# A change to a kernel

A Trainium2 kernel in Tile for eight cores. Each change is traced through the code before it is run; then its result is given, and at the end why.

## The inputs

From the reference program:

~~~python
D_MODEL = 1024
BATCH = 1
SEQ = 512
DEPTH = 1
GDN_HEADS = 8
GDN_DK = 128
GDN_DV = 128
GDN_CONV = 4
GDN_CHUNK = 64
FOX_HEADS = 8
FOX_DH = 128
FOX_BLOCK = 128
D_FF = 4 * D_MODEL
EPS = 1e-6
GDN_QK_W = GDN_HEADS * GDN_DK
GDN_V_W = GDN_HEADS * GDN_DV
FOX_W = FOX_HEADS * FOX_DH
IN_SPLITS = (GDN_QK_W, GDN_QK_W, GDN_V_W, GDN_V_W, GDN_HEADS, GDN_HEADS,
             FOX_W, FOX_W, FOX_W, FOX_HEADS, D_MODEL, D_MODEL)
N_IN = sum(IN_SPLITS)
kernel_name = "hybrid_gdn_fox_gated_merge_block"
_drawn_inputs = setup_float32
def setup_float32(seed: int = 0) -> dict:
    key = jax.random.key(0)
    ks = jax.random.split(key, 20)
    f32 = jnp.float32
    def nrm(k, shape, fan_in):
        return jax.random.normal(k, shape, f32) * (fan_in ** -0.5)
    def gain(k, shape):
        return 1.0 + 0.02 * jax.random.normal(k, shape, f32)
    dt = jnp.exp(jax.random.uniform(ks[5], (DEPTH, GDN_HEADS), f32,
                                    minval=float(np.log(1e-3)), maxval=float(np.log(1e-1))))
    return {
        "x": jax.random.normal(ks[0], (BATCH, SEQ, D_MODEL), f32),
        "norm_mix_g": gain(ks[1], (DEPTH, D_MODEL)),
        "w_in": nrm(ks[2], (DEPTH, D_MODEL, N_IN), D_MODEL),
        "gdn_conv_w": nrm(ks[3], (DEPTH, GDN_CONV, 2 * GDN_QK_W + GDN_V_W), GDN_CONV),
        "gdn_a_log": jnp.log(jax.random.uniform(ks[4], (DEPTH, GDN_HEADS), f32, minval=1.0, maxval=16.0)),
        "gdn_dt_bias": dt + jnp.log(-jnp.expm1(-dt)),
        "gdn_norm_g": gain(ks[6], (DEPTH, GDN_DV)),
        "fox_q_norm_g": gain(ks[7], (DEPTH, FOX_DH)),
        "fox_k_norm_g": gain(ks[8], (DEPTH, FOX_DH)),
        "fox_f_bias": jax.random.uniform(ks[9], (DEPTH, FOX_HEADS), f32, minval=2.0, maxval=6.0),
        "w_proj_gdn": nrm(ks[10], (DEPTH, GDN_V_W, D_MODEL), GDN_V_W),
        "w_proj_fox": nrm(ks[11], (DEPTH, FOX_W, D_MODEL), FOX_W),
        "w_out": nrm(ks[12], (DEPTH, D_MODEL, D_MODEL), D_MODEL),
        "norm_mlp_g": gain(ks[13], (DEPTH, D_MODEL)),
        "w_up": nrm(ks[14], (DEPTH, D_MODEL, D_FF), D_MODEL),
        "w_down": nrm(ks[15], (DEPTH, D_FF, D_MODEL), D_FF),
    }
def setup_float32(seed=0):
    import zlib
    import numpy as np
    out = dict(_drawn_inputs(seed))
    spreads = {}
    factors = {'norm_mix_g': 4.378,
     'gdn_norm_g': 8.0,
     'fox_q_norm_g': 8.0,
     'fox_k_norm_g': 8.0,
     'norm_mlp_g': 12.158}
    for name, (base, spread) in spreads.items():
        noise = np.random.default_rng([zlib.crc32(name.encode()), seed]).standard_normal(out[name].shape)
        drawn = base * np.exp(spread * noise) if base else spread * noise
        out[name] = __import__('jax').numpy.asarray(drawn.astype(out[name].dtype))
    for name, factor in factors.items():
        out[name] = (out[name] * factor).astype(out[name].dtype)
    return out
def setup_inputs():
    return {k: jnp.asarray(v).astype(jnp.bfloat16) for k, v in setup_float32(0).items()}
~~~

## The kernel

This version passes the check below. Parts that the changes do not touch are left out, as marked.

~~~python
import numpy as np
import ml_dtypes
import concourse.bass as bass
import concourse.tile as tile
from concourse import mybir
from concourse.libnrt import PhysicalAddress, get_dma_mask_from_physical, logical_to_physical_core_id
BF = mybir.dt.bfloat16
F32 = mybir.dt.float32
ALU = mybir.AluOpType
AF = mybir.ActivationFunctionType
AX = mybir.AxisListType
EPS = 1e-6
EIGHT = ("core_a", "core_b", "hbm")
GROUPS = [list(range(8))]
NEG = -1e30
def input_shard_spec():
    return {
        "gdn_a_log": (None, EIGHT),
        "gdn_dt_bias": (None, EIGHT),
        "fox_f_bias": (None, EIGHT),
        "w_proj_gdn": (None, None, "hbm"),
        "w_proj_fox": (None, None, "hbm"),
        "w_up": (None, None, "hbm"),
        "w_down": (None, None, "hbm"),
    }
def _consts():
    s = np.arange(128)[:, None]
    c = np.arange(128)[None, :]
    eye = np.eye(128, dtype=np.float32)
    ones = np.ones((128, 128), np.float32)
    parts = [eye, ones, np.where(s > c, NEG, 0.0), np.where(c > s, 1e30, 0.0)]
    for b in (1, 2, 4, 8, 16, 32, 64):
        parts.append(((s // (2 * b) == c // (2 * b)) & ((s // b) % 2 == 0) & ((c // b) % 2 == 1)).astype(np.float32))
    cb = np.concatenate(parts, axis=1).astype(ml_dtypes.bfloat16)
    return np.ascontiguousarray(cb)
def kernel(tc, ins, outs):
    nc = tc.nc
    V, S, P, T = nc.vector, nc.scalar, nc.gpsimd, nc.tensor
# ... lines 39 to 42 left out
    def wcols(off):
        return w_in[0, :, bass.ds(pid * 128 + off, 128)].rearrange("(k p) c -> p k c", p=128)
    with tc.sbuf_pool(name="sb", bufs=1) as pool, tc.psum_pool(name="ps", bufs=1) as pp:
        def sb(shape, dt, name, tag=None, bufs=1):
            if tag is None:
                return pool.tile(shape, dt, name=name)
            return pool.tile(shape, dt, name=name, tag=tag, bufs=bufs)
        def bank(tag, bufs):
            def f(dt=F32):
                shape = [128, 512] if dt == F32 else [128, 8, 128]
                return pp.tile(shape, dt, name="p_" + tag, tag=tag, bufs=bufs)
            return f
        class OrderedPE:
            prev = None
            on = False
            def chain(self, i):
                if self.on:
                    if self.prev is not None:
                        tc.add_manual_dep(i.ins, self.prev.name, mybir.DependencyInfo(mybir.DependencyClass.NoSync, mybir.DependencyReason.DATA), reason="pe order")
                    self.prev = i.ins
                return i
            def matmul(self, *a, **k):
                return self.chain(nc.tensor.matmul(*a, **k))
            def transpose(self, *a, **k):
                return self.chain(nc.tensor.transpose(*a, **k))
        T = OrderedPE()
        PJ, GD, FX, TN = bank("pj", 2), bank("gd", 3), bank("fx", 2), bank("tn", 1)
# ... lines 70 to 75 left out
        onef = sb([128, 128], F32, "onef")
# ... lines 77 to 104 left out
        def load_w(n, off):
            nonlocal wi
            if n != "gb":
                wt[n] = wta[:, wi]
                wi += 1
            return sy.dma_start(out=wt[n][:, :, :], in_=wcols(off))
        load_w("k", 1024)
        sy.dma_start(out=wab[:], in_=kp(w_in[0, :, 4096:4112]))
# ... lines 113 to 118 left out
        for i, n in enumerate(("gdn_dt_bias", "fox_f_bias", "gdn_a_log")):
            P.dma_start(out=hs[:, i:i + 1], in_=ins[n][0:1, 0:1].to_broadcast([128, 1]))
        P.dma_start(out=vec[16:17, :], in_=ins["fox_q_norm_g"][:, :])
        P.dma_start(out=vec[17:18, :], in_=ins["fox_k_norm_g"][:, :])
# ... lines 123 to 128 left out
        for n, off in (("fk", 5136), ("fq", 4112), ("fv", 6160), ("z", 3072), ("ga", 7192), ("gb", 8216)):
            lastw.append(load_w(n, off))
        eye = cb[:, 0:128]
        oneb = cb[:, 128:256]
        negm = cb[:, 256:384]
        negt = cb[:, 384:512]
        def lmask(i):
            return cb[:, 512 + 128 * i:640 + 128 * i]
        dstG = [sb([128, 8, 128], BF, f"dstG{i}") for i in range(2)]
        dstB = sb([128, 8, 128], BF, "dstB")
# ... lines 139 to 162 left out
        def a2a(dst, src, sem):
            inc = cc.remote_dma_broadcast_einops(dst, src, remote_sem=sem, rearrange="R p S f -> S p R f")
            cc.wait_inc(sem, inc, acquire=[dst])
        def ev(h, o, i):
            return S.activation(o, i, AF.Copy) if h else V.tensor_copy(o, i)
        with tc.collective(replica_groups=GROUPS, shared_outs=[dstG[0][:], dstG[1][:], dstB[:], dstA[:], mP[:]], sems=6) as cc:
            pw_ = FX()
# ... lines 170 to 172 left out
            def keep_warm(n):
                pw = FX()
                for i in range(n):
                    T.matmul(pw[:], zero[:, 0:128], zero[:], start=(i == 0), stop=(i == n - 1))
# ... lines 177 to 183 left out
            def sq_a(t):
                S.activation(sqj[:, 0:512], xr[:, t, 0:512], AF.Square, scale=1.0 / 32, accum_out=xs[:, 0, t:t + 1])
            def sq_v(t):
                return V.scalar_tensor_tensor(sqj2[:, 0:512], xr[:, t, 512:1024], 1.0 / 1024, xr[:, t, 512:1024], op0=ALU.mult, op1=ALU.mult, accum_out=xs[:, 1, t:t + 1])
            rxi = []
            def root(ts2):
                rxi.append(V.scalar_tensor_tensor(rx[:, ts2], xs[:, 0, ts2], EPS, xs[:, 1, ts2], op0=ALU.add, op1=ALU.add))
                return P.tensor_tensor(rx[:, ts2], rx[:, ts2], nhp[:, 0:2], op=ALU.pow)
            for t in range(4):
                sq_a(t)
# ... lines 194 to 198 left out
            def after(f):
                nonlocal behind
                with tc.issue_after(behind.ins):
                    behind = f()
            def diag(t):
                after(lambda: V.tensor_scalar(dgx[:, t, :], eye, rx[:, t:t + 1], None, op0=ALU.mult))
            diag(0)
            diag(1)
# ... lines 207 to 209 left out
            pv = TN()
            T.matmul(pv[:, 0:8], vec[0:8, :], eye[0:8, 0:8], start=True, stop=True)
            after(lambda: V.tensor_copy(mixg[:], pv[:, 0:8]))
            def turn(px_, tt, kk):
                for k2 in range(2):
                    k = 2 * kk + k2
                    for t2 in range(2):
                        T.matmul(px_[:, k2 * 256 + t2 * 128:k2 * 256 + t2 * 128 + 128], xr[:, 2 * tt + t2, k * 128:(k + 1) * 128], dgx[:, 2 * tt + t2, :], start=True, stop=True)
            def evac(px_, tt, kk):
                nonlocal last_uT
                tsl = slice(tt * 256, tt * 256 + 256)
                if kk % 2 == 0:
                    after(lambda: V.tensor_tensor(uT[:, 2 * kk:2 * kk + 2, tsl], px_[:].rearrange("p (k t) -> p k t", k=2),
                                                  mixg[:, 2 * kk:2 * kk + 2].unsqueeze(2).to_broadcast([128, 2, 256]), op=ALU.mult))
                    last_uT = behind
                else:
                    for k2 in range(2):
                        S.activation(uT[:, 2 * kk + k2, tsl], px_[:, k2 * 256:k2 * 256 + 256], AF.Copy, scale=mixg[:, 2 * kk + k2:2 * kk + k2 + 1])
            last_uT = None
            for kk in range(4):
                px_ = PJ() if kk < 2 else GD()
                turn(px_, 0, kk)
                if kk == 2:
# ... lines 233 to 236 left out
            for kk in range(4):
                px_ = (GD, FX, PJ, PJ)[kk]()
                turn(px_, 1, kk)
                evac(px_, 1, kk)
            pks = []
            def khalf(h):
                pk = FX()
                pks.append(pk)
                for k in (0, 1, 4, 5, 2, 3, 6, 7):
                    T.matmul(pk[:, 0:256], wt["k"][:, k, :], uT[:, k, 256 * h:256 * h + 256], start=(k == 0), stop=(k == 7))
# ... lines 247 to 253 left out
            def late(out, in_):
                ld = sy.dma_start(out=out, in_=in_)
                tc.add_manual_dep(ld.ins, chain[-3].ins.name, mybir.DependencyInfo(mybir.DependencyClass.Sync, mybir.DependencyReason.DATA), reason="pace")
                chain.append(ld)
# ... lines 258 to 264 left out
            def load_up(c):
                for u, roff in enumerate(sides):
                    late(wu[:, 4 * u:4 * u + 4, c * 512:(c + 1) * 512], kp(ins["w_up"][0, bass.ds(roff, 512), c * 512:(c + 1) * 512]))
# ... lines 268 to 270 left out
            def load_down(u):
                for k in range(0, 16, 4):
                    late(wd[u][:, k:k + 4, :], kp(ins["w_down"][0, bass.ds(dsides[u] + k * 128, 512), :]))
            tn0 = TN()
            pv2 = GD()[:, 0:32]
            wc = sb([128, 8, 3], BF, "wc")
            wab4 = wab[:].rearrange("p k (u h) -> p k u h", u=2)
            with tc.issue_after(last_pow.ins):
                P.tensor_copy(wc[:, :, 0:2], wab4[:, :, :, bass.ds(pg, 1)].rearrange("p k u h -> p k (u h)"))
                P.tensor_copy(wc[:, :, 2:3], wff[:, :, bass.ds(pg, 1)])
            T.matmul(pv2, vec[0:32, :], eye[0:32, 0:32], start=True, stop=True)
            vt = sb([128, 32], F32, "vt")
            V.tensor_copy(vt[:], pv2)
# ... lines 284 to 299 left out
            for i in range(4, 8):
                V.tensor_scalar(dg[:, i, :], eye, hcw[:, i:i + 1], None, op0=ALU.mult)
            with tc.issue_after(last_pow.ins):
                for i in (0, 1, 2, 3, 8, 9, 10, 11):
                    dgp = P.tensor_scalar(dg[:, i, :], eye, hcw[:, i:i + 1], None, op0=ALU.mult)
            with tc.issue_after(dgp.ins):
                xflat = xr[:].rearrange("p t d -> p (t d)")
# ... lines 307 to 310 left out
            hl_ins = {}
            def split(src, n, name):
                hl = sb([128, 2, n], BF, "hl" + name)
                V.tensor_copy(hl[:, 0, :], src)
                hl_ins[name] = V.tensor_tensor(hl[:, 1, :], src, hl[:, 0, :], op=ALU.subtract)
                return hl
            trib = sb([128, 128], BF, "trib")
            def col_bc(out, hl, t, rhs, start, stop):
                for u in range(2):
                    T.matmul(out, hl[:, u, t:t + 1].to_broadcast([128, 128]), rhs, start=(start and u == 0), stop=(stop and u == 1))
            def proj(pj, n, ks):
                for k in ks:
                    T.matmul(pj[:], wt[n][:, k, :], uT[:, k, :], start=(k == 0), stop=(k == 7))
            def proj_tok(pj, n, t):
                for k in range(8):
                    T.matmul(pj[:, t * 128:(t + 1) * 128], uT[:, k, t * 128:(t + 1) * 128], wt[n][:, k, :], start=(k == 0), stop=(k == 7))
            ch, pads, th_ins, ch_ins, pad_ins = {}, {}, {}, {}, {}
            def pad_of(n, pj, pe):
                pads[n] = sb([128, 515], BF, "pad" + n, "pad", 2)
                with tc.issue_after(ch_ins["k"].ins):
                    V.memset(pads[n][:, 0:3], 0.0)
                pad_ins[n] = ev(pe, pads[n][:, 3:515], pj[:])
            def conv(pc, ci, n, taps):
                for i in taps:
                    T.matmul(pc[:], dg[:, ci * 4 + i, :], pads[n][:, i:i + 512], start=(i == 0), stop=(i == 3))
            def silu(pc, n):
                th = sb([128, 512], BF, "th" + n, "th", 2)
                th_ins[n] = S.activation(th[:], pc[:], AF.Tanh)
                ch[n] = sb([128, 512], BF, "c" + n)
                for sl in ([slice(0, 512)] if n == "k" else [slice(0, 256), slice(256, 512)]):
                    ch_ins[n] = V.scalar_tensor_tensor(ch[n][:, sl], th[:, sl], 1.0, pc[:, sl], op0=ALU.add, op1=ALU.mult)
            def tok_sums(sq, lo):
                for t in range(4):
                    T.matmul(tn0[:, lo + t:lo + t + 1], sq[:, t * 128:(t + 1) * 128], oneb[:, 0:1], start=True, stop=True)
            def abf(ts_):
                for t in ts_:
                    for k in range(8):
                        T.matmul(tn0[:, t * 3:t * 3 + 3], uT[:, k, t * 128:(t + 1) * 128], wc[:, k, :], start=(k == 0), stop=(k == 7))
            pads["k"] = sb([128, 515], BF, "padk", "pad", 2)
            V.memset(pads["k"][:, 0:3], 0.0)
            def khalf_pad(h):
                khalf(h)
                V.tensor_copy(pads["k"][:, 3 + 256 * h:259 + 256 * h], pks[h][:, 0:256])
            abf((0, 1))
            khalf_pad(0)
            abf((2, 3))
            xx = sb([128, 2, 4], F32, "xx")
            pav = tn0[:, 0:12].rearrange("p (t u) -> p u t", u=3)
            V.tensor_scalar(xx[:, 0, :], pav[:, 0, :], hsf[:, 0:1], None, op0=ALU.add)
            V.tensor_scalar(xx[:, 1, :], pav[:, 2, :], hsf[:, 1:2], -1.0, op0=ALU.add, op1=ALU.mult)
            bb = sb([128, 4], F32, "bb")
            bb_i = V.tensor_copy(bb[:], pav[:, 1, :])
            with tc.issue_after(bb_i.ins):
                V.tensor_scalar(trib[:], negm, 0.0, None, op0=ALU.is_ge)
                V.tensor_scalar(trif[:], negm, 0.0, None, op0=ALU.is_ge)
            spx = sb([128, 2, 4], F32, "spx")
            sp_ins = S.activation(spx[:], xx[:], AF.Softplus)
            gg = sb([128, 4], F32, "gg")
            gg_i = V.tensor_scalar(gg[:], spx[:, 0, :], ea[:, 0:1], -1.0, op0=ALU.mult, op1=ALU.mult)
            hlg = split(gg[:], 4, "g")
            pre = sb([128, 8], F32, "pre")
            beta = sb([128, 4], F32, "beta")
            khalf_pad(1)
            kT = ch["k"] = sb([128, 512], BF, "ck")
            thk = sb([128, 512], BF, "thk", "th", 2)
            sqk = sb([128, 512], BF, "sqk", "sqs", 2)
            pG = tn0[:, 16:28]
            def kconv(h):
                sl = slice(256 * h, 256 * h + 256)
                pc = GD()[:, 0:256]
                for i in range(4):
                    T.matmul(pc, dg[:, 4 + i, :], pads["k"][:, 256 * h + i:256 * h + i + 256], start=(i == 0), stop=(i == 3))
                th_ins["k"] = S.activation(thk[:, sl], pc, AF.Tanh)
                ch_ins["k"] = V.scalar_tensor_tensor(kT[:, sl], thk[:, sl], 1.0, pc, op0=ALU.add, op1=ALU.mult)
            kconv(0)
            nG_after = ch_ins["k"]
            kconv(1)
            T.matmul(pG[:, 0:4], trif[:], gg[:], start=True, stop=True)
            T.matmul(pG[:, 8:12], onef[:], gg[:], start=True, stop=True)
            with tc.issue_after(ch_ins["k"].ins):
                for h in range(2):
                    sl = slice(256 * h, 256 * h + 256)
                    V.tensor_tensor(sqk[:, sl], kT[:, sl], kT[:, sl], op=ALU.mult)
            pq = PJ()
            with tc.issue_after(th_ins["k"].ins):
                S.activation(beta[:], bb[:], AF.Tanh, scale=0.5)
            with tc.issue_after(ch_ins["k"].ins):
                V.tensor_scalar(beta[:], beta[:], -0.5, -0.5, op0=ALU.mult, op1=ALU.add)
            nG = sb([128, 4], F32, "nG")
            with tc.issue_after(nG_after.ins):
                V.tensor_scalar(nG[:], pG[:, 0:4], -1.0, None, op0=ALU.mult)
            pge = FX()
            for t in range(4):
                col_bc(pge[:, t * 128:(t + 1) * 128], hlg, t, trib[:], True, False)
                T.matmul(pge[:, t * 128:(t + 1) * 128], eye, negm, start=False, stop=True)
            E = sb([128, 4, 128], BF, "E")
            for t in range(4):
                E_ins = S.activation(E[:, t, :], pge[:, t * 128:(t + 1) * 128], AF.Exp, bias=nG[:, t:t + 1])
            pkk = GD()
            for t in range(4):
                sl = slice(t * 128, (t + 1) * 128)
                T.matmul(pkk[:, sl], kT[:, sl], kT[:, sl], start=True, stop=True)
            tok_sums(sqk, 32)
            proj(pq, "q", range(0, 8))
            pv_ = PJ()
            sske = sb([128, 4], F32, "sske")
            V.tensor_scalar(sske[:], tn0[:, 32:36], EPS, None, op0=ALU.add)
            rk2 = sb([128, 4], F32, "rk2")
            V.reciprocal(rk2[:], sske[:])
            br = sb([128, 4], F32, "br")
            nbr = sb([128, 4], F32, "nbr")
            y_ins = V.tensor_tensor(nbr[:], rk2[:], beta[:], op=ALU.mult)
            irk = sb([128, 4], F32, "irk")
            Un = sb([128, 4, 128], BF, "Un")
            Ult = sb([128, 7, 4, 128], BF, "Ult", "Ult")
            Ul = [Ult[:, i] for i in range(7)]
            eye4 = eye.unsqueeze(1).to_broadcast([128, 2, 128])
            Yf = sb([128, 4, 128], BF, "Yf")
            YY = [None, None]
            XX = [None, None]
            def mask_level(eng, i, h):
                return eng.tensor_tensor(Ul[i][:, 2 * h:2 * h + 2, :], Un[:, 2 * h:2 * h + 2, :], lmask(i).unsqueeze(1).to_broadcast([128, 2, 128]), op=ALU.mult)
            def u_tile(t):
                with tc.issue_after(y_ins.ins):
                    return V.scalar_tensor_tensor(Un[:, t, :], pkk[:, t * 128:(t + 1) * 128], nbr[:, t:t + 1], E[:, t, :], op0=ALU.mult, op1=ALU.mult)
            def first(h):
                px = GD()
                for t in range(2):
                    T.matmul(px[:, t * 128:(t + 1) * 128], Ul[0][:, 2 * h + t, :], eye, start=True, stop=False)
                    T.matmul(px[:, t * 128:(t + 1) * 128], eye, eye, start=False, stop=True)
                XX[h] = sb([128, 2, 128], BF, f"X0{h}", f"X{h}", 2)
                return ev(1, XX[h][:], px[:, 0:256])
            for t in range(3):
                y_ins = u_tile(t)
            with tc.issue_after(y_ins.ins):
                y_ins = mask_level(V, 0, 0)
            y_ins = u_tile(3)
            with tc.issue_after(y_ins.ins):
                y_ins = mask_level(V, 0, 1)
            for h in range(2):
                YY[h] = sb([128, 2, 128], BF, f"Y0{h}", f"Y{h}", 2)
                with tc.issue_after(y_ins.ins):
                    y_ins = V.tensor_tensor(YY[h][:], Ul[0][:, 2 * h:2 * h + 2, :], eye4, op=ALU.add)
            proj(pv_, "v", (0,))
            first(0)
            proj(pv_, "v", (1, 2))
            x_i = first(1)
            with tc.issue_after(x_i.ins):
                pad_of("q", pq, 1)
            with tc.issue_after(y_ins.ins):
                V.tensor_scalar(br[:], nbr[:], -1.0, None, op0=ALU.mult)
            with tc.issue_after(y_ins.ins):
                mask_level(V, 1, 1)
            mk = mask_level(P, 1, 0)
            for i in range(2, 7):
                for h in range(2):
                    with tc.issue_after(mk.ins):
                        mk = mask_level(P, i, h)
                if i == 3:
                    with tc.issue_after(mk.ins):
                        mk = P.tensor_tensor(irk[:], sske[:], hp[:], op=ALU.pow)
            proj(pv_, "v", (3, 4, 5, 6, 7))
            pad_of("v", pv_, 1)
            V.memset(pre[:, 0:1], 0.0)
            V.tensor_copy(pre[:, 1:2], spx[:, 1, 0:1])
            V.tensor_tensor(pre[:, 2:3], spx[:, 1, 0:1], spx[:, 1, 1:2], op=ALU.add)
            V.tensor_tensor(pre[:, 3:4], pre[:, 2:3], spx[:, 1, 2:3], op=ALU.add)
            V.tensor_copy(pre[:, 4:8], spx[:, 1, :])
            hlp = split(pre[:], 8, "p")
            G = sb([128, 4], F32, "G")
            V.tensor_copy(G[:], pG[:, 0:4])
            eG = sb([128, 4], F32, "eG")
            S.activation(eG[:], pG[:, 0:4], AF.Exp)
            decl = sb([128, 4], F32, "decl")
            S.activation(decl[:], pG[:, 8:12], AF.Exp)
            dG = sb([128, 4], F32, "dG")
            with tc.issue_after(y_ins.ins):
                V.tensor_tensor(dG[:], pG[:, 8:12], G[:], op=ALU.subtract)
            S.activation(dG[:], dG[:], AF.Exp)
            eGb = sb([128, 512], BF, "eGb")
            brd = sb([128, 4], F32, "brd")
            V.tensor_tensor(brd[:], br[:], dG[:], op=ALU.mult)
            neG = sb([128, 4], F32, "neG")
            with tc.issue_after(y_ins.ins):
                V.tensor_scalar(neG[:], eG[:], -1.0, None, op0=ALU.mult)
            srcG = [sb([128, 8, 128], BF, f"srcG{i}") for i in range(2)]
            srcB = sb([128, 8, 128], BF, "srcB")
            srcA = sb([128, 8, 128], BF, "srcA")
            at = sb([128, 4, 128], BF, "at")
            kt = sb([128, 4, 128], BF, "kt")
            ke = sb([128, 4, 128], BF, "ke")
            vt2 = sb([128, 4, 128], BF, "vt2")
            qd = sb([128, 512], BF, "qd")
            eq = sb([128, 4], F32, "eq")
            fv = sb([128, 4, 128], BF, "fv")
            ncms = {}
            rrn = sb([128, 4], F32, "rrn")
            sz = sb([128, 4, 128], BF, "sz")
            pn_i = {}
            fx, fsq, frr, fraw = {}, {}, {}, {}
            def filler():
                qT = None
                def stats(n, lo):
                    tok_sums(fsq[n], lo)
                    ms = sb([128, 4], F32, "ms" + n)
                    V.tensor_scalar(ms[:], tn0[:, lo:lo + 4], 1.0 / 128, EPS, op0=ALU.mult, op1=ALU.add)
                    frr[n] = sb([128, 4], F32, "rr" + n)
                    holder["pow" + n] = P.tensor_tensor(frr[n][:], ms[:], nhp[:], op=ALU.pow)
                    if n == "fq":
                        nms = sb([128, 4], F32, "nms")
                        V.tensor_scalar(nms[:], ms[:], -1.0, None, op0=ALU.mult)
                        P.tensor_tensor(rrn[:], nms[:], frr[n][:], op=ALU.mult)
                def rsplit(n, mark):
                    with tc.issue_after(holder[mark].ins):
                        frr[n] = split(frr[n][:], 4, n)
                        holder["hl" + n] = hl_ins[n]
                def normed(n, mark, bank_=None):
                    pb = (bank_ or FX)()
                    for t in range(4):
                        col_bc(pb[:, t * 128:(t + 1) * 128], frr[n], t, eye, True, True)
                    fx[n] = sb([128, 512], BF, "n" + n)
                    def fin(h, mark=mark):
                        sl = slice(256 * h, 256 * h + 256)
                        with tc.issue_after(holder[mark].ins):
                            holder["nfk"] = V.tensor_tensor(fx[n][:, sl], fraw[n][:, sl], pb[:, sl], op=ALU.mult)
                    return fin
                def zproj():
                    pz = PJ()
                    for t in range(4):
                        proj_tok(pz, "z", t)
                        if t < 3:
                            yield
                    tz = sb([128, 512], BF, "tz", "th", 2)
                    S.activation(tz[:], pz[:], AF.Tanh, scale=0.5)
                    holder["z"] = (tz, pz)
                    yield
                def zgate():
                    tz, pz = holder["z"]
                    with tc.issue_after(holder["sc"].ins):
                        for h in range(2):
                            sl = slice(256 * h, 256 * h + 256)
                            V.scalar_tensor_tensor(sz[:, 2 * h:2 * h + 2, :], tz[:, sl].rearrange("p (t c) -> p t c", t=2), 1.0, pz[:, sl].rearrange("p (t c) -> p t c", t=2), op0=ALU.add, op1=ALU.mult)
                pns = {}
                def fox_a(t):
                    n = (t + 1) * 128
                    psc = FX()
                    T.matmul(psc[:, 0:n], fraw["fq"][:, t * 128:n], fx["fk"][:, 0:n], start=True, stop=False)
                    T.matmul(psc[:, t * 128:n], eye, negt, start=False, stop=True)
                    sc = sb([128, 512], F32, f"sc{t}", "sc", 2)
                    mx = sb([128, 1], F32, f"mx{t}")
                    with tc.issue_after(holder["at"].ins):
                        holder["sc"] = V.tensor_tensor_reduce(sc[:, 0:n], psc[:, 0:n], ncms[t][:, 0:n], frr["fq"][:, t:t + 1], 3e38, ALU.add, ALU.min, mx[:])
                    pr = sb([128, 512], BF, f"pr{t}", "pr", 2)
                    rs = sb([128, 1], F32, f"rs{t}")
                    S.activation(pr[:, 0:n], sc[:, 0:n], AF.Exp, bias=mx[:, 0:1], scale=-1.0, accum_out=rs[:])
                    ri = sb([128, 1], F32, f"ri{t}")
                    V.reciprocal(ri[:], rs[:])
# ... lines 568 to 570 left out
                def fox_b1(t):
                    ptp = (GD if t == 1 else PJ)(BF)
                    for j in range(t + 1):
                        T.transpose(ptp[:, j, :], pns[t][:, j * 128:(j + 1) * 128], eye)
                    pTs[t] = sb([128, 4, 128], BF, f"pT{t}", "raw", 2)
                    with tc.issue_after((holder["sc"] if t == 3 else pn_i[t]).ins):
                        holder[f"pT{t}"] = ev(0, pTs[t][:, 0:t + 1, :], ptp[:, 0:t + 1, :])
                def fox_b2(t):
                    pob = FX()
                    for j in range(t + 1):
                        T.matmul(pob[:, 0:128], fv[:, j, :], pTs[t][:, j, :], start=(j == 0), stop=(j == t))
                    S.activation(srcB[:, 2 * t:2 * t + 2, :], pob[:, 0:128].unsqueeze(1).to_broadcast([128, 2, 128]), AF.Copy)
                def convs(ci, n):
                    pc = PJ()
                    conv(pc, ci, n, (0, 1))
                    yield
                    conv(pc, ci, n, (2, 3))
                    silu(pc, n)
                    yield
                def foxproj(n):
                    pj = PJ()
                    for k in range(0, 8, 2):
                        proj(pj, n, (k, k + 1))
                        if k < 6:
                            yield
                    fraw[n] = sb([128, 512], BF, "raw" + n, "raw", 2)
                    fsq[n] = sb([128, 512], BF, "sqf" + n, "sqs", 2)
                    fi = S.activation(fsq[n][:], pj[:], AF.Square)
                    with tc.issue_after(fi.ins):
                        if n == "fq":
                            S.activation(fraw[n][:], pj[:], AF.Copy, scale=gqk[:, 0:1])
                        else:
                            S.activation(fraw[n][:], pj[:], AF.Copy)
                    yield
                pg1 = PJ()
                for t in range(4):
                    col_bc(pg1[:, t * 128:(t + 1) * 128], hlg, t, trib[:], True, True)
                S.activation(eGb[:], pg1[:], AF.Exp)
                yield
                yield from convs(2, "v")
                yield from convs(0, "q")
                qT = ch["q"]
                ptk = GD(BF)
                for t in range(4):
                    T.transpose(ptk[:, t, :], kT[:, t * 128:(t + 1) * 128], eye)
                for t in range(4):
                    T.transpose(ptk[:, 4 + t, :], ch["v"][:, t * 128:(t + 1) * 128], eye)
                yield
                def vt2_of(t):
                    with tc.issue_after(holder["amark"].ins):
                        S.activation(vt2[:, t, :], ptk[:, 4 + t, :], AF.Copy, scale=irk[:, t:t + 1])
                with tc.issue_after(holder["xm"].ins):
                    V.tensor_copy(kt[:], ptk[:, 0:4, :])
                for t in range(4):
                    ke_i = P.tensor_scalar(ke[:, t, :], kt[:, t, :], neG[:, t:t + 1], None, op0=ALU.mult)
                vt2_of(0)
                vt2_of(1)
                fk_ = foxproj("fk")
                next(fk_)
                yield
                next(fk_)
                yield
                next(fk_)
                vt2_of(2)
                vt2_of(3)
                yield
                next(fk_)
                with tc.issue_after(ke_i.ins):
                    qd_i = P.tensor_tensor(qd[:], qT[:], eGb[:], op=ALU.mult)
                yield
                fq_ = foxproj("fq")
                next(fq_)
                yield
                next(fq_)
                stats("fk", 48)
                with tc.issue_after(holder["powfk"].ins):
                    P.tensor_scalar(eye2[:], eye, 2.0, None, op0=ALU.mult)
                yield
                next(fq_)
                yield
                next(fq_)
                rsplit("fk", "mark")
                sqq = sb([128, 512], BF, "sqq", "sqs", 2)
                S.activation(sqq[:], qT[:], AF.Square)
                yield
                gz = zproj()
                next(gz)
                yield
                next(gz)
                stats("fq", 56)
                yield
                nfk = normed("fk", "vB")
                nfk(0)
                pcm = FX()
                def cum(t):
                    sl = slice(t * 128, (t + 1) * 128)
                    col_bc(pcm[:, sl], hlp[:, :, 4:8], t, trib[:], True, t == 0)
                    if t:
                        col_bc(pcm[:, sl], hlp[:, :, 0:4], t, oneb, False, True)
                cum(0)
                yield
                nfk(1, "mark")
                cum(1)
                pqk = PJ()
                for t in range(4):
                    sl = slice(t * 128, (t + 1) * 128)
                    T.matmul(pqk[:, sl], kT[:, sl], qT[:, sl], start=True, stop=True)
                tok_sums(sqq, 40)
                yield
                cum(2)
                cum(3)
                for t in (3, 2, 1, 0):
                    n = (t + 1) * 128
                    ncms[t] = sb([128, n], F32, f"ncm{t}")
                    S.activation(ncms[t][:], pcm[:, 0:n], AF.Copy, scale=rrn[:, t:t + 1])
                with tc.issue_after(holder["nfk"].ins):
                    V.tensor_scalar(eq[:], tn0[:, 40:44], EPS, EPS * 128.0, op0=ALU.add, op1=ALU.mult)
                    for h in range(2):
                        holder["at"] = V.tensor_tensor(at[:, 2 * h:2 * h + 2, :], pqk[:, 256 * h:256 * h + 256].rearrange("p (t c) -> p t c", t=2), E[:, 2 * h:2 * h + 2, :], op=ALU.mult)
                next(gz)
                yield
                fox_a(3)
                next(gz)
                out_a(0)
                out_a(1)
                yield
                pj = TN()
                proj_tok(pj, "fv", 0)
                fox_a(2)
# ... lines 700 to 735 left out
            def transposed():
                pt = TN(BF)
                for t in range(4):
                    T.transpose(pt[:, t, :], oas[t][:], eye)
                return pt
            def gate(gi, n):
                pj = PJ()
                for k in range(0, 8, 2):
                    proj(pj, n, (k, k + 1))
                    if k < 6:
                        yield
                sg = srcG[gi]
                S.activation(sg[:, 0::2, :], pj[:].rearrange("p (q t) -> p q t", q=4), AF.Tanh, scale=0.5)
                holder["srcG"] = V.tensor_copy(sg[:, 1::2, :], sg[:, 0::2, :])
                yield
# ... lines 751 to 753 left out
            def fill(n=1):
                for _ in range(n):
                    if not done and next(fill_it, done) is done:
                        done.append(1)
            for i in range(1, 7):
                Ws = []
                for h in range(2):
                    pw = GD()
                    for t in range(2):
                        T.matmul(pw[:, t * 128:(t + 1) * 128], Ul[i][:, 2 * h + t, :], XX[h][:, t, :], start=True, stop=True)
                    W = sb([128, 2, 128], BF, f"W{i}{h}", f"W{h}", 2)
                    holder["mark"] = V.tensor_tensor(W[:], pw[:, 0:256].rearrange("p (t c) -> p t c", t=2), eye4, op=ALU.add)
                    Ws.append(W)
                fill(1)
                for h in range(2):
                    W, Y = Ws[h], YY[h]
# ... lines 770 to 775 left out
                    if i < 6:
                        XX[h] = sb([128, 2, 128], BF, f"X{i}{h}", f"X{h}", 2)
                        xi = ev(h, XX[h][:], py[:, 256:512])
                        if h == 0:
                            holder["xm"] = xi
                        YY[h] = sb([128, 2, 128], BF, f"Y{i}{h}", f"Y{h}", 2)
                        holder["amark"] = ev(1, YY[h][:], py[:, 0:256])
                    else:
                        holder["Yf%d" % h] = ev(h, Yf[:, 2 * h:2 * h + 2, :], py[:, 0:256])
                fill(1)
            Y = Yf
# ... lines 787 to 789 left out
            for t in range(4):
                T.matmul(pxk[:, t * 128:(t + 1) * 128], ke[:, t, :], Y[:, t, :], start=True, stop=True)
            ev(1, nXk[:, 0:2, :], pxk[:, 0:256])
            ev(1, nXk[:, 2:4, :], pxk[:, 256:512])
            oss = sb([128, 4], F32, "oss")
            fo = sb([128, 4], F32, "fo")
            oas = {}
            pos = {}
            def out_a(t):
                po = pos[t] = GD()
                T.matmul(po[:, 0:128], at[:, t, :], vAs[t][:], start=True, stop=(t == 0))
                if t:
                    T.matmul(po[:, 0:128], qd[:, t * 128:(t + 1) * 128], Sbs[t][:], start=False, stop=True)
                osq = sb([128, 128], BF, f"osq{t}", "osq", 2)
                S.activation(osq[:], po[:, 0:128], AF.Square, scale=128 ** -0.5, accum_out=oss[:, t:t + 1])
                P.tensor_tensor(fo[:, t:t + 1], oss[:, t:t + 1], eq[:, t:t + 1], op=ALU.add)
                P.tensor_tensor(fo[:, t:t + 1], fo[:, t:t + 1], nhp[:, 0:1], op=ALU.pow)
            def out_b(t):
                oas[t] = sb([128, 128], BF, f"oa{t}")
                with tc.issue_after(pn_i[(3, 1, 1, 0)[t]].ins):
                    V.scalar_tensor_tensor(oas[t][:], pos[t][:, 0:128], fo[:, t:t + 1], sz[:, t, :], op0=ALU.mult, op1=ALU.mult)
            Sf = Sb = None
            vAs, Sbs = [], [None]
            for t in range(4):
                pv_ = GD()
                T.matmul(pv_[:, 0:128], Y[:, t, :], vt2[:, t, :], start=True, stop=(t == 0))
                if t:
                    T.matmul(pv_[:, 0:128], nXk[:, t, :], Sb[:], start=False, stop=True)
                if t < 3:
                    vB = sb([128, 128], BF, f"vB{t}", "vB", 2)
# ... lines 820 to 824 left out
                if t < 3:
# ... lines 826 to 832 left out
                    else:
                        V.scalar_tensor_tensor(nSb[:], Sf[:], decl[:, t:t + 1], pS[:, 0:128], op0=ALU.mult, op1=ALU.add)
                        holder["mark"] = V.scalar_tensor_tensor(nSf[:], Sf[:], decl[:, t:t + 1], pS[:, 0:128], op0=ALU.mult, op1=ALU.add)
                    Sf, Sb = nSf, nSb
                    Sbs.append(Sb)
# ... lines 838 to 855 left out
            tc.add_manual_dep(chain[n0].ins, holder["srcG"].ins.name, mybir.DependencyInfo(mybir.DependencyClass.Sync, mybir.DependencyReason.DATA), reason="behind the exchange")
            ph = [GD(), GD()]
            for m in range(8):
                T.matmul(ph[m // 4][:, (m % 4) * 128:(m % 4 + 1) * 128], xo[:, m * 128:(m + 1) * 128], eye2[:], start=(m % 4 == 0), stop=False, skip_group_check=True)
            hv = nc.vector.partition_id() & 1
            hoff = nc.s_assert_within(hv, 0, 1) * 4
            pst_ = sb([128, 3, 4, 128], BF, "pst_", "uT")
            mO, tb, ta = pst_[:, 0], pst_[:, 1], pst_[:, 2]
            pyb = PJ()
            for m in range(4):
                for r in range(8):
                    T.matmul(pyb[:, m * 128:(m + 1) * 128], wpb[:, r, m * 128:(m + 1) * 128], dstB[:, r, :], start=(r == 0), stop=(r == 7))
            mi = V.scalar_tensor_tensor(tb[:], dstG[1][:, bass.ds(hoff, 4), :], 1.0, pyb[:].rearrange("p (m t) -> p m t", m=4), op0=ALU.add, op1=ALU.mult)
            pya = [PJ(), FX()]
            for mh, lo, hi in ((0, 0, 2), (1, 2, 4)):
                n = hi - lo
# ... lines 872 to 874 left out
                with tc.issue_after(mi.ins):
                    V.scalar_tensor_tensor(ta[:, lo:hi, :], dstG[0][:, bass.ds(hoff + lo, n), :], 1.0, pya[mh][:, 0:n * 128].rearrange("p (m t) -> p m t", m=n), op0=ALU.add, op1=ALU.mult)
                mi = V.tensor_tensor(mO[:, lo:hi, :], ta[:, lo:hi, :], tb[:, lo:hi, :], op=ALU.add)
            p2p(lambda r: [(mP[:, 2 * i:2 * i + 2, :], mO[:, 2 * i:2 * i + 2, :], cc.sems[4 + i], mP[:, 2 * i:2 * i + 2, :]) for i in range(2)], lambda r: r ^ 1, 16)
            for rr_, src in ((0, mO), (4, mP)):
                steps = [(r, m) for r in range(2) for m in range(8)]
                steps += [(r, m) for m in range(8) for r in (2, 3)] if rr_ else [(r, m) for r in (2, 3) for m in range(8)]
                for r, m in steps:
                    o_ = ph[m // 4][:, (m % 4) * 128:(m % 4 + 1) * 128]
                    last_wo = T.matmul(o_, wo[:, rr_ + r, m * 128:(m + 1) * 128], src[:, r, :], start=False,
                                       stop=(rr_ == 4 and r == 3 and m % 4 == 3), skip_group_check=True)
                    if rr_ == 4 and r == 0 and m == 0:
                        wd[1] = sb([128, 16, 512], BF, "wd1", "wta")
# ... lines 888 to 890 left out
                        tc.add_manual_dep(chain[n0].ins, last_wo.ins.name, mybir.DependencyInfo(mybir.DependencyClass.Sync, mybir.DependencyReason.DATA), reason="behind the exchange")
            hg = sb([128, 8, 128], BF, "hg", "Ult")
            for m in range(0, 8, 2):
                V.tensor_tensor(hg[:, m:m + 2, :], ph[m // 4][:, (m % 4) * 128:(m % 4) * 128 + 256].rearrange("p (m t) -> p m t", m=2),
                                hmg[:, m:m + 2].unsqueeze(2).to_broadcast([128, 2, 128]), op=ALU.mult)
            hT = sb([128, 4, 128], BF, "hT", "sqj")
            sqh = sb([128, 8, 128], BF, "sqh", "sqj2")
# ... lines 898 to 901 left out
        with tc.collective(replica_groups=GROUPS, shared_outs=[actP[:]] + [e_[:] for e_ in every], sems=8) as cc:
            act = sb([128, 16, 128], BF, "act", "dgt")
            for c in range(4):
                pu = PJ()
                for k in range(8):
                    for m in range(4):
                        T.matmul(pu[:, m * 128:(m + 1) * 128], wu[:, k, (c * 4 + m) * 128:(c * 4 + m + 1) * 128], hg[:, k, :], start=(k == 0 and m == 0), stop=(k == 7 and m == 3), skip_group_check=True)
                ru = sb([128, 4, 128], BF, f"ru{c}", "pr", 2)
                S.activation(ru[:], pu[:], AF.Relu)
                V.tensor_tensor(act[:, c * 4:c * 4 + 4, :], ru[:], ru[:], op=ALU.mult)
                if c == 1:
                    pst = TN()
                    for m in range(8):
                        T.matmul(pst[:, 0:1], sqh[:, m, :], oneb[:, 0:1], start=(m == 0), stop=(m == 7))
                    rme = sb([128, 1], F32, "rme")
                    V.tensor_scalar(rme[:], pst[:, 0:1], 1.0 / 1024, EPS, op0=ALU.mult, op1=ALU.add)
                    r2 = sb([128, 1], F32, "r2")
                    V.reciprocal(r2[:], rme[:])
                    pht = GD(BF)
                    for m in range(4):
                        T.transpose(pht[:, m, :], hT[:, m, :], eye)
                    hf = sb([128, 512], BF, "hf", "raw", 2)
                    S.activation(hf[:], pht[:, 0:4, :].rearrange("p m t -> p (m t)"), AF.Copy)
            csl = [slice(4 * c, 4 * c + 4) for c in range(4)]
            p2p(lambda r: [(actP[:, c_, :], act[:, c_, :], cc.sems[i], actP[:, c_, :]) for i, c_ in enumerate(csl)], lambda r: r ^ 1, 16)
            part = sb([128, 512], BF, "part", "pn", 2)
            pds = [FX(), FX(), PJ(), PJ()]
            for src, w_, last in ((act, wd[0], False), (actP, wd[1], True)):
                for ks in ([range(16)] if last else [range(12), range(12, 16)]):
                    for n in range(4):
                        for k in ks:
                            T.matmul(pds[n][:, 0:128], src[:, k, :], w_[:, k, n * 128:(n + 1) * 128], start=(k == 0 and not last), stop=(k == 15 and last))
            for n in range(4):
                cs = slice(n * 128, (n + 1) * 128)
                V.scalar_tensor_tensor(part[:, cs], pds[n][:, 0:128], r2[:, 0:1], hf[:, cs], op0=ALU.mult, op1=ALU.add)
            def piece(n):
                return every[n // 2][:, :, (n % 2) * 128:(n % 2) * 128 + 128]
# ... lines 939 to 944 left out
~~~

## The check

Each version is built for the chip and then run in the instruction-level simulator with its race detector on. The run must end, and the outputs must be finite and agree with the reference within bounds. A version can fail by a data race, a semaphore race, a deadlock, NaN or inf, wrong values, a read of memory that it has not written, or a refusal by the build. The simulator fills memory that was never written with NaN and refuses most reads of bytes that still belong to an earlier tile. Tile gives a tile its slot at its first write; tiles of one tag take their slots in the order in which the code first writes them, while other ready work may be reordered; a deadlock over slots is found when the kernel is built. The race detector takes semaphore waits and drains, with what follows from them, as order. Queue order serves between TensorE's matmuls and transposes, except in the row-tile case below; on another engine it does not order a compute instruction's write after an earlier compute instruction's read, whatever the distance. It also counts as data races, when nothing orders them, two engines on one PSUM bank and 32-partition quadrant, reads included; two matmuls from different row tiles of one tiling mode into one bank and quadrant; and two Pool instructions in which different Q7 cores both read or both write the same 16 partitions, the cores being counted from each operand's start partition. A wait on an engine's compute instruction covers its earlier compute instructions. Most reads of SBUF or PSUM bytes last written under another tensor's name are refused, padding included.

## Change 1, to the kernel above

~~~diff
--- before.py
+++ after.py
@@ -368,7 +368,7 @@
             gg = sb([128, 4], F32, "gg")
             gg_i = V.tensor_scalar(gg[:], spx[:, 0, :], ea[:, 0:1], -1.0, op0=ALU.mult, op1=ALU.mult)
             hlg = split(gg[:], 4, "g")
-            pre = sb([128, 8], F32, "pre")
+            pre = sb([128, 4], F32, "pre")
             beta = sb([128, 4], F32, "beta")
             khalf_pad(1)
             kT = ch["k"] = sb([128, 512], BF, "ck")
@@ -401,16 +401,20 @@
                 V.tensor_scalar(nG[:], pG[:, 0:4], -1.0, None, op0=ALU.mult)
             pge = FX()
             for t in range(4):
-                col_bc(pge[:, t * 128:(t + 1) * 128], hlg, t, trib[:], True, False)
-                T.matmul(pge[:, t * 128:(t + 1) * 128], eye, negm, start=False, stop=True)
-            E = sb([128, 4, 128], BF, "E")
-            for t in range(4):
-                E_ins = S.activation(E[:, t, :], pge[:, t * 128:(t + 1) * 128], AF.Exp, bias=nG[:, t:t + 1])
+                for u in range(2):
+                    T.matmul(pge[:, t * 128:(t + 1) * 128], hlg[:, u, t:t + 1].to_broadcast([128, 128]), trib[:], start=(t == 0 and u == 0), stop=(t == 3 and u == 1), skip_group_check=True)
+            eGb = sb([128, 512], BF, "eGb")
+            S.activation(eGb[:], pge[:], AF.Exp)
             pkk = GD()
             for t in range(4):
                 sl = slice(t * 128, (t + 1) * 128)
                 T.matmul(pkk[:, sl], kT[:, sl], kT[:, sl], start=True, stop=True)
             tok_sums(sqk, 32)
+            for t in range(4):
+                T.matmul(pge[:, t * 128:(t + 1) * 128], eye, negm, start=False, stop=True, skip_group_check=True)
+            E = sb([128, 4, 128], BF, "E")
+            for t in range(4):
+                E_ins = S.activation(E[:, t, :], pge[:, t * 128:(t + 1) * 128], AF.Exp, bias=nG[:, t:t + 1])
             proj(pq, "q", range(0, 8))
             pv_ = PJ()
             sske = sb([128, 4], F32, "sske")
@@ -436,17 +440,17 @@
             def first(h):
                 px = GD()
                 for t in range(2):
-                    T.matmul(px[:, t * 128:(t + 1) * 128], Ul[0][:, 2 * h + t, :], eye, start=True, stop=False)
-                    T.matmul(px[:, t * 128:(t + 1) * 128], eye, eye, start=False, stop=True)
+                    T.matmul(px[:, t * 128:(t + 1) * 128], Ul[0][:, 2 * h + t, :], eye, start=True, stop=True)
                 XX[h] = sb([128, 2, 128], BF, f"X0{h}", f"X{h}", 2)
-                return ev(1, XX[h][:], px[:, 0:256])
+                with tc.issue_after(u_last.ins):
+                    return V.tensor_tensor(XX[h][:], px[:, 0:256].rearrange("p (t c) -> p t c", t=2), eye4, op=ALU.add)
             for t in range(3):
                 y_ins = u_tile(t)
             with tc.issue_after(y_ins.ins):
                 y_ins = mask_level(V, 0, 0)
             y_ins = u_tile(3)
             with tc.issue_after(y_ins.ins):
-                y_ins = mask_level(V, 0, 1)
+                u_last = y_ins = mask_level(V, 0, 1)
             for h in range(2):
                 YY[h] = sb([128, 2, 128], BF, f"Y0{h}", f"Y{h}", 2)
                 with tc.issue_after(y_ins.ins):
@@ -475,8 +479,12 @@
             V.tensor_copy(pre[:, 1:2], spx[:, 1, 0:1])
             V.tensor_tensor(pre[:, 2:3], spx[:, 1, 0:1], spx[:, 1, 1:2], op=ALU.add)
             V.tensor_tensor(pre[:, 3:4], pre[:, 2:3], spx[:, 1, 2:3], op=ALU.add)
-            V.tensor_copy(pre[:, 4:8], spx[:, 1, :])
-            hlp = split(pre[:], 8, "p")
+            T.matmul(tn0[:, 64:68], onef[:], pre[:], start=True, stop=True)
+            e0 = sb([128, 1], F32, "e0")
+            V.tensor_copy(e0[:], eye[:, 0:1])
+            run = sb([128, 4], F32, "run")
+            V.scalar_tensor_tensor(run[:], tn0[:, 64:68], e0[:, 0:1], spx[:, 1, :], op0=ALU.mult, op1=ALU.add)
+            hlp = split(run[:], 4, "p")
             G = sb([128, 4], F32, "G")
             V.tensor_copy(G[:], pG[:, 0:4])
             eG = sb([128, 4], F32, "eG")
@@ -487,7 +495,6 @@
             with tc.issue_after(y_ins.ins):
                 V.tensor_tensor(dG[:], pG[:, 8:12], G[:], op=ALU.subtract)
             S.activation(dG[:], dG[:], AF.Exp)
-            eGb = sb([128, 512], BF, "eGb")
             brd = sb([128, 4], F32, "brd")
             V.tensor_tensor(brd[:], br[:], dG[:], op=ALU.mult)
             neG = sb([128, 4], F32, "neG")
@@ -602,11 +609,6 @@
                         else:
                             S.activation(fraw[n][:], pj[:], AF.Copy)
                     yield
-                pg1 = PJ()
-                for t in range(4):
-                    col_bc(pg1[:, t * 128:(t + 1) * 128], hlg, t, trib[:], True, True)
-                S.activation(eGb[:], pg1[:], AF.Exp)
-                yield
                 yield from convs(2, "v")
                 yield from convs(0, "q")
                 qT = ch["q"]
@@ -664,9 +666,7 @@
                 pcm = FX()
                 def cum(t):
                     sl = slice(t * 128, (t + 1) * 128)
-                    col_bc(pcm[:, sl], hlp[:, :, 4:8], t, trib[:], True, t == 0)
-                    if t:
-                        col_bc(pcm[:, sl], hlp[:, :, 0:4], t, oneb, False, True)
+                    col_bc(pcm[:, sl], hlp, t, trib[:], True, True)
                 cum(0)
                 yield
                 nfk(1, "mark")
~~~

### Trace

1. The hunks in order.
 - `pre` shrinks from `[128, 8]` to `[128, 4]`.
 - `pge` (FX bank) first receives the hlg/trib sums with one `start`, is read into `eGb`, then gets `negm` added after `tok_sums`, then is read into `E`.
 - `first(h)` drops the `eye, eye` matmul (GD bank) and adds `eye4` on Vector under `issue_after(u_last.ins)`. `u_last` is new.
 - A matmul into `tn0[:, 64:68]`, tiles `e0` and `run`, and a split of `run` replace the 8-wide split.
 - The old `eGb` tile line goes.
 - The `pg1` PJ bank, its Exp and one `yield` go.
 - `cum` becomes one `col_bc` pair.

2. `pge`, first batch. At t=0, u=0 `start` is true: the bank's written bits are cleared and columns 0:128 overwritten. At t=0, u=1 the bits are set, so it adds. At t=1, u=0 `start` is false, but bits 128:256 were cleared and not yet set, so it overwrites; u=1 adds. At t=3 columns 384:512 behave alike. The Trainium skill's PSUM page names this idiom: `first_mm` on the first matmul in the bank and quadrant, later groups on disjoint columns. Could t=1 be issued before t=0? Both u=0 matmuls read `hlg[:, 0]` and `trib`, but `T` is `OrderedPE`, whose `chain` orders each matmul after the one before it, so t=0 comes first; its write also gives the tile its slot.

3. `pge`, second batch. `S.activation(eGb[:], pge[:], AF.Exp)` reads all 512 columns. Each `T.matmul(..., eye, negm, start=False, stop=True, skip_group_check=True)` overwrites part of what was read, so a tracked wait on Scalar precedes it. That also keeps PE and Scalar off the bank at once. Bits are still set, since a Scalar read does not change them and `stop` has no effect on them, so -1e30 is added above G. `E` then reads the same sums as before the change. A synchronised read of a partial sum is permitted on hardware.

4. `eGb` value. The removed `pg1` was `col_bc(..., hlg, t, trib[:], True, True)`: hi and lo parts against `trib`. The new first batch has the same operands. `eGb` is now created before this write, and its reader `qd_i = P.tensor_tensor(qd[:], qT[:], eGb[:], ...)` comes much later under the same name. No second `eGb` tile remains.

5. `first(h)`. Was identity plus transpose, in fp32, rounded once to bf16. Now the PSUM transpose plus `eye4` is rounded once to bf16. `px[:, 0:256]` viewed `[128, 2, 128]` matches `eye4` and `XX[h]`. One PSUM input and one SBUF input, bf16 output in SBUF: legal on Vector. t=1's `start=True` clears t=0's bits, but that slice is already final. `u_last` is assigned before `first(0)` is called, and `eye4` is defined above.

6. Does the engine change of `x_i` break `with tc.issue_after(x_i.ins): pad_of("q", pq, 1)`? `x_i` is now a Vector instruction, so the edge falls on the Vector memset of `pads["q"]` instead of the Scalar copy. The memset also follows `ch_ins["k"]`; both lie earlier in the code. The Scalar copy still waits for `pq` by data. No cycle: `x_i` waits for `u_last` and the PE transposes, neither of which waits for `pads["q"]`. The GD slots: `pkk` is freed by the four `u_tile` reads, which precede `u_last`, so `px` obtains slots.

7. Offsets. `pre` columns are 0, s0, s0+s1, s0+s1+s2, all written before the matmul reads them. `onef` against `pre` gives on every partition the column total; both operands are fp32, as in `T.matmul(pG[:, 8:12], onef[:], gg[:], ...)`. `e0` is column 0 of `eye`: 1 on partition 0, otherwise 0. So `run[0, t]` holds total + spx, and other partitions hold spx alone. `trib` is `negm >= 0`, true where s <= c; partition 0 is included for every c. Sum over k of run·trib is thus total + inclusive prefix, what the old `hlp[:, :, 0:4]` against `oneb` added for t>0. For t=0 the total is 0. For t=3 it is three chunks' sum.

8. Precision of `run`. Hi plus lo bf16 carries about 16 bits; a partition-0 value of some tens loses below about 1e-3 in a log weight. That is small against bf16 weights, and the old split carried rounding of its own. Indices: `hlp` is `[128, 2, 4]`; `t:t+1` reaches 3:4. In bounds.

9. `tn0[:, 64:68]`. Printed users take 0:12, 16:28, 32:36, 40:44, 48:52, 56:60; none overlaps. Its `start=True` clears bits across the bank: is a group open there? The multi-k `abf` groups finish before `spx`, through which `pre` depends on them. The rest are single matmuls except the two-operand fp32 ones, each written once. The Vector read, with `e0` as an fp32 pointer scalar and `spx` in SBUF, has one PSUM input. `tn0` is replaced only by the `TN()` in the later `fv` step, after the `eq` read, so the reader `run` does not keep it too long.

10. The removed `yield` moves every filler piece one `fill` earlier. Are the markers present? New step 1 is `convs(2, "v")`, needing `pads["v"]`, written before the loop. Step 5 makes `ptk`; step 6 reads `holder["xm"]` and `holder["amark"]`. With the two printed fills per trip, step 6 is at the end of i=3; both were set from i=1 on. `powfk` is set by `stats` in the same step 11. `mark` is set at i=1.

11. Later markers. `normed("fk", "vB")` moves from step 17 to 16, and `out_a(1)`, which needs `vAs[1]`, from 20 to 19. Twelve fills are printed in the i loop; the ones among the t loop, and the `vB` marker, are left out, so these two cannot be placed exactly. At four and seven fills past the loop, nothing printed shows them too early.

12. Slots after the shift. `ptk` now takes a GD slot at the middle of i=3, between the `W` reads and the `py` banks. Both `pw` banks have been read by their `W` by then, so with three slots one is `ptk`'s and two rotate until `vt2_of(3)`. PJ loses one user (`pg1`), so `convs` takes its slot once `pq` is read into `pads["q"]`. Program order remains a feasible schedule.

13. Space: `pre` and `hlp` shrink, `e0` and `run` add a few dozen bytes per partition.

14. Weighing. No printed line yields a race, an unwritten read or altered values. The riskiest new access is adding `negm` into `pge` after Scalar read it; it is closed by the write-after-read dependency on `S.activation(eGb[:], pge[:], AF.Exp)` together with the still-set bits. What remains is the shifted filler against unseen fill lines. The forecast is a pass.

Verdict before the run: it passes the check (chance of passing: 82 in 100).

### Result

The version passed the check.

## Why change 1 passed

A near version produced NaN or inf:

~~~text
concourse.bass_interp.WorkerFailure: Worker process crashed during simulation: 1 (exit code 1), 2 (exit code 1), 3 (exit code 1), 4 (exit code 1), 5 (exit code 1), 6 (exit code 1), 7 (exit code 1), 8 (exit code 1)
Worker 1 raised bass_rust.NonfiniteError: dt.float32@p_fx_446_set:[[512, 128], [1, 128]]_acted has 5460 nonfinite elements, 33.3251953125%
(The other workers' errors are in this exception's `raised`, and on stderr.)
~~~

From that version to this one:

~~~diff
--- before.py
+++ after.py
@@ -402,5 +402,6 @@
             pge = FX()
             for t in range(4):
-                col_bc(pge[:, t * 128:(t + 1) * 128], hlg, t, trib[:], True, True)
+                for u in range(2):
+                    T.matmul(pge[:, t * 128:(t + 1) * 128], hlg[:, u, t:t + 1].to_broadcast([128, 128]), trib[:], start=(t == 0 and u == 0), stop=(t == 3 and u == 1), skip_group_check=True)
             eGb = sb([128, 512], BF, "eGb")
             S.activation(eGb[:], pge[:], AF.Exp)
~~~

The change could most easily have broken at the late mask matmul on `pge`: `eye, negm` with `start=False` must add to sums that already stand in all four column slices. On trn2, the Trainium skill's PSUM page says a starting matmul clears the written bits of the whole bank in its quadrants, and a matmul without start overwrites where the bit is clear. `start=(t == 0 and u == 0)` leaves one clear, before all sums.

In the near version, `col_bc(..., True, True)` started anew for each t. The sums themselves stayed right, so `eGb` was sound, but after t=3 only columns 384:512 kept their bits. The mask then replaced the sums in columns 0:384, and `E` there became exp(`nG`) where `negm` is 0, which can overflow.

The message fits exactly. Its pattern is one 128 by 128 activation on an FX bank. `negm` is 0 at 128−s columns of row s, and rows 24 to 127 give 104+103+…+1 = 5460 values of 16384, 33.325%. That rows 24 onward are those that overflow is inferred from the count. Which t of 0 to 2 it was is not printed.

In the kernel before the change each mask matmul followed its own slice's sums before the next start.

The trace in hindsight. The forecast was right. Steps 2 and 3 decided it: one start for the bank, then bits still set when the mask is added. Recounted: twelve printed fills in the i loop, `ptk` at fill 5 and the first two `vt2_of` calls at fill 6, both in i=3, the other two at fill 8, `normed` at 16, `out_a(1)` at 19. The feasible slot order in step 12 rested on a guess about the scheduler. Step 11 rested on left-out lines. The pass settles these for the simulated build: the earlier markers exist and the slots suffice. It also shows that the step 8 precision loss stays within the check. A chip run is not run.

To carry over. When a matmul without start is moved behind other groups in the same PSUM bank, check that no later start in that bank and quadrant cleared the bits of the columns it must add to.
